# A change to a kernel

A Trainium2 kernel in raw Bass. Each change is traced through the code before it is run; then its result is given, and at the end why.

## The inputs

From the reference program:

~~~python
D_MODEL = 1024
BATCH = 1
SEQ = 256
DEPTH = 1
DEC_BATCH = 1
DEC_SEQ = 64
PAST_LEN = 128
CHUNK = 64
GLA_HEADS = 4
GLA_DK = D_MODEL // 2 // GLA_HEADS
GLA_DV = D_MODEL // GLA_HEADS
GLA_RANK = 16
GLA_GATE_NORM = 16.0
GLA_NORM_EPS = 1e-5
RWKV_HEAD = 64
RWKV_DIM = D_MODEL
RWKV_HEADS = RWKV_DIM // RWKV_HEAD
RWKV_W_RANK = 64
RWKV_A_RANK = 64
RWKV_G_RANK = 128
RWKV_GN_EPS = 64e-5
SSM_INNER = 2 * D_MODEL
SSM_HEADDIM = 64
SSM_HEADS = SSM_INNER // SSM_HEADDIM
SSM_GROUPS = 4
SSM_STATE = 128
SSM_CONV = 4
SSM_CONV_DIM = SSM_INNER + 2 * SSM_GROUPS * SSM_STATE
SSM_NORM_EPS = 1e-5
N_EXPERTS = 64
TOP_K = 8
N_EXPERT_GROUPS = 8
TOPK_GROUPS = 4
D_EXPERT = D_MODEL // 4
D_SHARED = D_EXPERT
ROUTED_SCALE = 2.5
MOE_BLOCK = 256
DN_ALPHA = (2.0 * DEPTH) ** 0.25
DN_BETA = (8.0 * DEPTH) ** -0.25
LN_EPS = 1e-5
N_GATE = 3 * D_MODEL
GLA_PROJ = 2 * GLA_HEADS * GLA_DK + 2 * GLA_HEADS * GLA_DV + GLA_RANK
SSM_PROJ = SSM_INNER + SSM_CONV_DIM + SSM_HEADS
~~~

The reference program's inputs, by name, type and shape:

~~~text
x_prompt: float32 [1, 256, 1024]
x_sample: float32 [1, 64, 1024]
state_gla: float32 [1, 1, 4, 128, 256]
state_rwkv: float32 [1, 1, 16, 64, 64]
state_rwkv_shift: float32 [1, 1, 1, 3328]
state_ssm: float32 [1, 1, 32, 64, 128]
state_ssm_conv: float32 [1, 1, 3, 3072]
ln_in_g: float32 [1024]
ln_in_b: float32 [1024]
w_in: float32 [1, 1024, 14640]
gla_wa2: float32 [1, 16, 512]
gla_ba: float32 [1, 512]
gla_norm_g: float32 [1, 256]
gla_wo: float32 [1, 1024, 1024]
rwkv_mu: float32 [1, 3328]
rwkv_w0: float32 [1, 1024]
rwkv_w2: float32 [1, 64, 1024]
rwkv_a0: float32 [1, 1024]
rwkv_a2: float32 [1, 64, 1024]
rwkv_g2: float32 [1, 128, 1024]
rwkv_k_k: float32 [1, 1024]
rwkv_k_a: float32 [1, 1024]
rwkv_r_k: float32 [1, 16, 64]
rwkv_ln_g: float32 [1, 1024]
rwkv_ln_b: float32 [1, 1024]
rwkv_wo: float32 [1, 1024, 1024]
ssm_conv_w: float32 [1, 4, 3072]
ssm_conv_b: float32 [1, 3072]
ssm_dt_bias: float32 [1, 32]
ssm_a_log: float32 [1, 32]
ssm_d: float32 [1, 32]
ssm_norm_g: float32 [1, 2048]
ssm_wo: float32 [1, 2048, 1024]
w_out: float32 [1, 1024, 1024]
ln1_g: float32 [1, 1024]
ln1_b: float32 [1, 1024]
w_router: float32 [1, 1024, 64]
router_bias: float32 [1, 64]
exp_w1: float32 [1, 64, 1024, 256]
exp_w3: float32 [1, 64, 1024, 256]
exp_w2: float32 [1, 64, 256, 1024]
sh_w1: float32 [1, 1024, 256]
sh_w3: float32 [1, 1024, 256]
sh_w2: float32 [1, 256, 1024]
ln2_g: float32 [1, 1024]
ln2_b: float32 [1, 1024]
~~~

## The kernel

This version passes the check below. Parts that the changes do not touch are left out, as marked.

~~~python
import concourse.bass as bass
from concourse import mybir
from contextlib import ExitStack
FP32 = mybir.dt.float32
I32 = mybir.dt.int32
ALU = mybir.AluOpType
ACT = mybir.ActivationFunctionType
AX = mybir.AxisListType
D = 1024
KT = D // 128
NTOK = 320
TT3 = 3
L = 64
NCH = NTOK // L
NPC = NCH - 1
HIST = 3
CW = HIST + L
T_RW = 0
T_MISC = 26
T_XBC = 27
T_Z = 51
T_GLA = 67
T_GATE = 91
# ... lines 24 to 29 stand in the diff
N_RW = PRE + HEAD_R
N_S0 = N_RW + NCH * FILL
N_SSM = N_S0 + HEAD_S
N_G0 = N_SSM + NCH * FILL_S
N_GLA = N_G0 + HEAD_G
assert N_GLA + NPC * FILL_G == NT and N_S0 >= T_GLA and N_G0 >= T_GATE
V_MU, V_W0, V_A0, V_KK, V_KA, V_RK, V_LNG, V_LNB = 0, 26, 34, 42, 50, 58, 66, 74
V_BA, V_GNG, V_CW, V_CB, V_SNG, V_DSK, V_DTB, V_ALOG, V_TOK8 = 82, 86, 88, 184, 208, 224, 240, 241, 242
NV = 245
C_ID, C_ONE, C_BLK, C_M2, C_ML, C_E, C_RST, C_LH, C_PM, C_SEL, C_TRI, C_IOTA = (
    0, 128, 256, 384, 512, 576, 640, 1152, 1280, 1296, 1328, 1456)
NC = 1456 + NTOK
# ... lines 42 to 44 left out
NE, TOPK, NG, DE = 64, 8, 8, 256
CAP = 64
NP = NE // 2
SENT = NP - 2
NBLK = NTOK // CAP
FETCHED = (6, 11, 16, 21, 26)
SLOTS = NTOK * TOPK
MIX_ORDER = (0, 2, 3, 1)
STEP_ORDER = (0, 2, 1, 3)
MERGE_BANKS = ((0, 1, 2, 2), (3, 5, 4, 4))
def hybrid_layer(nc, io):
    ctx = ExitStack()
    with ctx:
        sems = {}
        def sem(name):
            if name not in sems:
                sems[name] = ctx.enter_context(nc.semaphore(name))
            return sems[name]
        ut = nc.dram_tensor("projected", (NT, 128, NCH, CW), FP32, kind="Internal").ap()
        token_rows = nc.dram_tensor("token_rows", (NTOK, D), FP32, kind="Internal").ap()
        slots = nc.dram_tensor("expert_rows", (SLOTS, D), FP32, kind="Internal").ap()
        PS = ctx.enter_context(nc.psum_tensor("PS", [128, 8, 512], FP32))
        def sb(name, *shape):
            return ctx.enter_context(nc.sbuf_tensor(name, [128, *shape], FP32))
        CON = sb("constants", NC)
        VEC = sb("feature_vectors", NV)
        HISTS = sb("history", NT, 2, HIST)
        H0 = sb("h0", TT3, D)
        H0T = sb("h0T", KT, NTOK)
        REGION = sb("region", 53100 - (NC + NV + NT * 6 + TT3 * D + KT * NTOK))
# ... lines 75 to 77 left out
        at = [0]
# ... lines 79 to 88 left out
        def shaped(v, *shape):
            names = "abcd"[:len(shape)]
            if len(shape) <= 1:
                return v
            return v.rearrange(f"p ({' '.join(names)}) -> p {' '.join(names)}",
                               **{k: s for k, s in zip(names[1:], shape[1:])})
# ... lines 95 to 102 left out
        def bank(b, *shape, n=512):
            return shaped(PS[:, b, 0:n], *shape)
        def split(b, o=0):
            return lambda j: shaped(PS[:, b + j // 4, o:o + 256], 4, L)[:, j % 4]
        def pair(b, o=0):
# ... lines 108 to 110 left out
        def banks(b, k, *shape):
            v = PS[:, b:b + k, :].rearrange("p b n -> p (b n)")
            return shaped(v, *shape)
        WR = take(RING, KT, 128)
        STG = take(RING, NCH, CW)
        OT = take(32, NTOK)
        mixer_base = at[0]
# ... lines 118 to 123 stand in the diff
        PSK, PSI = take(2, 8, L), take(2, 8, L)
        SB, SK = take(8, 2, L), take(8, 2, L)
        PTT = take(8, 2, L)
        SHO, GLAST, GSL = take(2, 26), take(8), take(L)
# ... lines 128 to 134 stand in the diff
        XDT, XET = take(16, L), take(16, L)
        BT2, CT, BTM, CBM = take(4, 2, L), take(4, L), take(4, 128), take(4, L)
        T1, AB, LB, DT, AC, SELL = take(L), take(L), take(L), take(L), take(L), take(32)
# ... lines 138 to 141 left out
        assert at[0] <= REGION.shape[1], at[0]
        SUMS4 = [bank(0 if c == NPC else 3, 4, L, n=256) for c in range(NCH)]
        at[0] = mixer_base
# ... lines 145 to 147 left out
        mixer_end = max(at[0], 24576)
        at[0] = mixer_base
        GT = take(24, NCH, L)
        GTF = GT.rearrange("p t c w -> p t (c w)")
        slot = [[REGION[:, (2 * r + i) * 6144:(2 * r + i) * 6144 + 6144] for i in range(2)] for r in range(3)]
        W13 = [[v[:, 0:4096] for v in pair] for pair in slot]
        W2 = [[v[:, 4096:6144] for v in pair] for pair in slot]
        ROWS = [shaped(REGION[:, (24576 if k < 3 else 0) + k % 3 * 4096:][:, 0:4096], 4, D) for k in range(6)]
        assert mixer_base + 24 * NTOK <= mixer_end
        at[0] = mixer_end
        MG, MTMP, WOUT = take(8, NTOK), take(2, NTOK), take(KT, D)
        assert at[0] <= 36864
        at[0] = 36864
        OH, XE, Y, ACC = take(2, 3, 128), take(KT, 128), take(2, D), take(3, D)
# ... lines 162 to 168 left out
        at[0] = 36864
        WRT, RB, SCO, CHO, TIE3 = take(KT, NE), take(NE), take(3, NE), take(3, NE), take(3, NE)
# ... lines 171 to 186 left out
        def sum_rows(e, k):
# ... lines 188 to 195 left out
            else:
                e.tensor_copy(ROWS[k][64:128, 0, 0:512], rw[:, 0, 512:D])
                e.drain()
                e.tensor_tensor(ACC[:, 2, 0:512], ACC[:, 2, 0:512], ROWS[k][:, 0, 0:512], ALU.add)
# ... lines 200 to 203 left out
        DOWN_BASE = (16 * mixer_loads(3), 192, 192)
        def overflowed(e):
            e.wait_ge(sem("flag"), 1)
# ... lines 207 to 213 stand in the diff
        GBR = REGION[0:16, mixer_base + 2 * D + 48:mixer_base + 2 * D + 176]
        GB = REGION[:, mixer_base + 2 * D + 176:mixer_base + 2 * D + 192]
        EVICTED = 2 * TT3 - 1
        block = ctx.enter_context(nc.Block())
        ENG = 4
        def meet(e, k):
            e.drain().then_inc(sem("phase_over"), 1)
            e.wait_ge(sem("phase_over"), ENG * k)
# ... lines 222 to 230 stand in the diff
                    sp.wait_ge(sem("tile_done"), n - RING + 1)
                sp.dma_start(WR[:, i, :, :], io['w_in'][n, :, :, :]).then_inc(sem(f"weights_in{i}"), 16)
            for i in range(RING):
                weights(0, i, first=True)
            sp.dma_start(CON[:, 128:], io['consts'][:, 128:]).then_inc(sem("consts_in_or_rows_kept"), 16)
            sp.dma_start(VEC[:, :], io['vecs']).then_inc(sem("vectors_in"), 16)
            sp.dma_start(HISTS[:, :, :, :], io['hist']).then_inc(sem("vectors_in"), 16)
            for k in range(2):
                sp.dma_start(LNB[:, k, :], io['lnv'][k:k + 1, :].to_broadcast([128, D])).then_inc(sem("ln_in"), 16)
            for k in range(2):
                sp.dma_start(LORA[64 * k:64 * k + 64], io['small_w'][64 * k:64 * k + 64, k * D:k * D + D]
                             ).then_inc(sem("small_w_in"), 16)
            sp.dma_start(G2, io['small_w'][:, 2 * D:3 * D]).then_inc(sem("small_w_in"), 16)
            def first_rows(a, e):
                for i in range(RING):
                    sp.wait_ge(sem(f"store_done{i}"), 16 * ((e - 1 - i) // RING + 2))
                sp.dma_start(USS[:, 0, a:e], ut[a:e, :, 0, HIST:CW].rearrange("t p w -> p t w")).then_inc(sem("rw_us0"), 16)
# ... lines 248 to 254 stand in the diff
                    weights(m, i)
            first_rows(10, 18)
            for n in range(PRE - RING, N_RW):
                weights(n // RING, n % RING)
            first_rows(18, T_MISC)
            def chunk_rows(c):
# ... lines 261 to 263 left out
                sp.dma_start(USS[:, c % 2], ut[0:26, :, c, HIST:CW].rearrange("t p w -> p t w")).then_inc(sem(f"rw_us{c % 2}"), 16)
# ... lines 265 to 267 left out
            def state_out(s):
                sp.wait_ge(sem("rw_state"), NPC + 1 + s)
                sp.dma_start(io['out_rwkv'][s], SS).then_inc(sem("state_out"), 16)
# ... lines 271 to 275 left out
            for s in range(2):
                sp.dma_start(io['out_shift'][s], SHO[:, s]).then_inc(sem("last_rows_out"), 16)
# ... lines 278 to 286 left out
            sp.dma_start(SS, io['st_rwkv']).then_inc(sem("state_in"), 16)
            fill_weights(NPC, range(RING, FILL))
            def conv_rows(c):
                if c > 0:
                    sp.wait_ge(sem("ss_bcs"), c + 1)
                sp.dma_start(XC, ut[T_XBC:T_XBC + 24, :, c, HIST:CW].rearrange("t p w -> p t w")).then_inc(sem("conv_in"), 16)
            def dt_rows(c):
                sp.wait_ge(sem("rows_free"), c + 1)
                sp.dma_start(UM, ut[T_MISC, :, c, HIST:CW]).then_inc(sem("rows_in"), 16)
# ... lines 296 to 304 left out
            for s in range(2):
                sp.dma_start(io['out_conv'][s], CVO[:, s]).then_inc(sem("last_rows_out"), 16)
# ... lines 307 to 309 left out
            for i in range(RING):
                sp.wait_ge(sem(f"store_done{i}"), 16 * (N_S0 // RING + 1))
            def z_rows(c):
                sp.wait_ge(sem("ss_z_free"), c + 1)
                sp.dma_start(UZ, ut[T_Z:T_Z + 16, :, c, HIST:CW].rearrange("t p w -> p t w")).then_inc(sem("ss_z_in"), 16)
# ... lines 315 to 324 left out
            sp.dma_start(io['out_ssm'][0], SN).then_inc(sem("state_out"), 16)
            sp.wait_ge(sem("state_out"), 48)
            sp.dma_start(SN, io['st_ssm']).then_inc(sem("state_in"), 16)
# ... lines 328 to 330 left out
            sp.dma_start(io['out_ssm'][1], SN).then_inc(sem("state_out"), 16)
            weights((N_GLA - 1) // RING, (N_GLA - 1) % RING)
            sp.wait_ge(sem("phase_over"), ENG * 3)
            sp.dma_start(WA2, io['small_w'][:, 3 * D:3 * D + 512]).then_inc(sem("small_w_in"), 16)
            for i in range(RING):
                sp.wait_ge(sem(f"store_done{i}"), 16 * ((T_GATE - 1 - i) // RING + 2))
            def gla(c):
                sp.wait_ge(sem("rows_free"), c + (NCH + 2))
                sp.dma_start(UA, ut[T_MISC, :, c, HIST:CW]).then_inc(sem("rows_in"), 16)
                sp.wait_ge(sem("gate_silu"), c + NCH)
                sp.dma_start(UG, ut[T_GLA:T_GLA + 24, :, c, HIST:CW].rearrange("t p w -> p t w")).then_inc(sem("rows_in"), 16)
                for f in range(FILL_G if c is not NPC else 0):
                    weights(c * (FILL_G // RING) + (N_GLA + f) // RING, (N_GLA + f) % RING)
            def gla_out(s):
                sp.wait_ge(sem("gl_state"), (NPC if s == 0 else NCH) + 1)
                sp.dma_start(io['out_gla'][s], SG).then_inc(sem("state_out"), 16)
# ... lines 347 to 350 left out
            def mixer_weights(d, q, done):
                sp.wait_ge(sem("tile_done"), done)
                sp.dma_start(WR[:, q, :, :], io['wo'][d, q, :, :, :]).then_inc(sem(f"weights_in{q}"), 16)
# ... lines 354 to 356 left out
            sp.dma_start(SG, io['st_gla']).then_inc(sem("state_in"), 16)
            for k, q in enumerate(MIX_ORDER[:3]):
                mixer_weights(1, q, NT + 1 + k)
            for k in range(2):
                sp.dma_start(LN1[:, k, :], io['lnv'][2 + k:3 + k, :].to_broadcast([128, D])).then_inc(sem("ln_in"), 16)
            gla_out(1)
            sp.wait_ge(sem("phase_over"), ENG * 4)
            for i in range(RING):
                sp.wait_ge(sem(f"store_done{i}"), 16 * ((NT + RING - 1 - i) // RING + 1))
            def gates(d, p):
                for g in range(3):
                    sp.dma_start(GT[:, 8 * g + d, :, :], ut[T_GATE + 8 * g + d, :, :, HIST:CW]).then_inc(sem(f"gates_in{p}"), 16)
# ... lines 369 to 380 left out
            sp.dma_start(WOUT, io['w_out']).then_inc(sem("w_out_in"), 16)
            with sp.Fori(1, 3) as d2:
                for p in range(2):
                    merge_loads(d2 * 2 + p, p)
            merge_loads(6, 0)
# ... lines 386 to 395 stand in the diff
                sp.dma_start(W2[r][i], io['moe_w'][e, :, 4096:6144]).then_inc(sem(DOWN_IN[r]), 16)
            for e in (0, 1, 2, 4, 5, 3):
                if e == 4:
                    sp.wait_ge(sem("w_out_done"), TT3)
                if e == 3:
                    sp.wait_ge(sem("h_ready"), 2 * TT3)
                    for t in range(TT3):
                        w = 128 if t < 2 else 64
                        sp.dma_start(token_rows[t * 128:t * 128 + w, :], H0[0:w, t, :]).then_inc(sem("consts_in_or_rows_kept"), 16)
# ... lines 405 to 416 left out
            for k in range(2):
                sp.dma_start(LN2[:, k, :], io['lnv'][4 + k:5 + k, :].to_broadcast([128, D])).then_inc(sem("ln_in"), 16)
            def rows_in(k):
                t = k // 2
                if k < 4:
                    rows = slots[t * 1024:t * 1024 + 1024, :].rearrange("(p k) d -> p k d", k=8)[:, k % 2 * 4:k % 2 * 4 + 4, :]
                else:
                    rows = slots[2048 + (k - 4) * 256:2304 + (k - 4) * 256, :].rearrange("(p k) d -> p k d", k=4)
                sp.dma_start(ROWS[k][0:128 if k < 4 else 64], rows).then_inc(sem(f"rows_in{k}"), 16)
            sp.wait_ge(sem("pair_done"), SENT)
            sp.wait_ge(sem("rows_out"), SENT + 2)
            for k in range(4):
                if k == 3:
# ... lines 430 to 436 stand in the diff
                    sp.dma_start(slots[a * 128:a * 128 + 128, :], ROWS[0][:, 0, :]).then_inc(sem("slots_zero"), 16)
                sp.wait_ge(sem("slots_zero"), 16 * (SLOTS // 128) * 2)
                with sp.Fori(0, NP) as m:
# ... lines 440 to 447 left out
            for k, t in enumerate((1, 0)):
                sp.wait_ge(sem("scaled"), k + 1)
                sp.dma_start(io['out_y'][t], ACC[:, t, :]).then_inc(sem("y_out"), 16)
            sp.wait_ge(sem("scaled"), TT3)
            for h in range(2):
                sp.dma_start(io['out_y'][2, 0:64, 512 * h:512 * h + 512], head(ACC, h)[:, 2, 0:512]).then_inc(sem("y_out"), 16)
            sp.wait_ge(sem("y_out"), 16 * (TT3 + 1))
        @block.tensor
        def _(pe):
            mm, turned = nc.tensor.matmul, nc.tensor.transpose
            def project_part(m, i, ks):
                n = m * RING + i
                if ks[0] == 0:
                    pe.wait_ge(sem(f"weights_in{i}"), (m + 1) * 16)
                    pe.wait_ge(sem("tile_moved"), n + 1)
                for k in ks:
                    last = mm(PS[:, 6 + i % 2, 0:NTOK], WR[:, i, k, :], H0T[:, k, :], start=(k == 0), stop=(k == KT - 1))
                if ks[-1] == KT - 1:
# ... lines 466 to 471 stand in the diff
                for k in range(KT):
                    last = mm(PS[:, 6 + i, cols], WR[:, i, k, :], H0T[:, k, cols], start=(k == 0), stop=(k == KT - 1))
                return last
            for t in range(2):
                pe.wait_ge(sem("h_ready"), t + 1)
                for k in range(KT):
                    last = turned(bank(2 * t + k // 4, 4, 128)[:, k % 4], H0[:, t, k * 128:k * 128 + 128], ID)
                last.then_inc(sem("h_turned"), 1)
            pe.wait_ge(sem("tile_moved"), 2)
# ... lines 481 to 483 left out
            for k in range(KT):
                last = mm(bank(4 + k // 4, 4, 128)[:, k % 4, 0:64], H0[0:64, 2, k * 128:k * 128 + 128], ID[0:64, 0:64],
# ... lines 486 to 489 left out
            pe.wait_ge(sem("h0T_ready"), EVICTED)
            pe.wait_ge(sem("consts_in_or_rows_kept"), 16)
            for i in range(2):
# ... lines 493 to 501 stand in the diff
                for a in range(4):
                    for j in (a, 4 + a):
                        for x in range(2):
                            last = mm(head(out(j), 1 - x if across and j > 3 else x), head(lhs(j), x), head(rhs(j), x), **kw)
                return last
            def heads_onto(out, lhs, rhs, across, first, end):
                for a in range(4):
                    for j in (a, 4 + a):
                        for x in range(2):
                            last = mm(head(out(j), 1 - x if across and j > 3 else x), head(lhs(j), x), head(rhs(j), x),
                                      start=first and a == 0, stop=end, skip_group_check=True)
# ... lines 513 to 538 left out
            def rwkv(c, ahead):
                def fill(f, ks=range(KT)):
                    project_part(c * (FILL // RING) + (N_RW + f) // RING, (N_RW + f) % RING, ks)
                first, second = range(KT // 2), range(KT // 2, KT)
# ... lines 543 to 553 left out
                for u, lhs in ((w, BIN), (banks(2, 2, 8, 2, L), KIN)):
                    heads(lambda j: u[:, j], lambda j: lhs[:, j], lambda j: AR[:, j], True, **full).then_inc(sem("rw_scores"), 1)
# ... lines 556 to 704 left out
            def gla(c):
# ... lines 706 to 722 left out
                if c is NPC:
                    pe.wait_ge(sem("tile_moved"), NT + 2)
# ... lines 725 to 766 left out
            def merge_part(d, q, b):
                pe.wait_ge(sem(f"weights_in{q}"), d * 16 + 16 * ((NT + RING - 1 - q) // RING + 1))
# ... lines 769 to 771 left out
                last.then_inc(sem("tile_done"), 1)
# ... lines 773 to 791 left out
            for k in range(KT):
                if k == KT - 1:
                    pe.wait_ge(sem("merged"), 8)
                for h in range(2):
# ... lines 796 to 802 stand in the diff
                              start=(k == 0), stop=(k == KT - 1))
                return last
            def turn_rows(t):
                pe.wait_ge(sem("h_ready"), 2 * TT3 - t)
                for k in range(KT):
                    last = turned(bank(2 * t + k // 4, 4, 128)[:, k % 4], H0[:, t, k * 128:k * 128 + 128], ID)
                last.then_inc(sem("h_turned"), 1)
            def logits(t):
                pe.wait_ge(sem("h0T_ready"), EVICTED + TT3 - t)
                for k in range(KT):
                    for q in range(2 if t < 2 else 1):
                        o = t * 128 + 64 * q
                        last = mm(head(PS, q)[:, 2 * t, 0:NE], H0T[:, k, o:o + 64], WRT[:, k, :], start=(k == 0), stop=(k == KT - 1))
                last.then_inc(sem("logits"), 1)
            w13 = shaped(W13[1][1], KT, 512)
            def shared_hidden(f, cols, ks=range(KT)):
                for k in ks:
                    last = mm(PS[:, 4 + f, cols], w13[:, k, f * 128:f * 128 + 128], H0T[:, k, cols],
# ... lines 821 to 824 left out
            turn_rows(2)
            w_out(0, 0)
            turn_rows(1)
# ... lines 828 to 834 stand in the diff
            pe.wait_ge(sem("scores"), 1)
            shared_hidden(0, later)
            turn_rows(0)
# ... lines 838 to 844 left out
            for t in range(TT3):
                for u in range(t + 1):
                    last = mm(PS[:, 3, t * NE:t * NE + NE], TRI if u == t else ONE, CHO[:, u, :], start=(u == 0), stop=(u == t))
            for u in range(TT3):
                last = mm(PS[:, 3, 192:192 + NE], ONE, CHO[:, u, :], start=(u == 0), stop=(u == TT3 - 1))
# ... lines 850 to 893 left out
            def hidden(n, r, loads):
                pe.wait_ge(sem("x_left"), n + 2)
                pe.wait_ge(sem(f"weights_in{r}"), loads * 32 + 16 * mixer_loads(r))
# ... lines 897 to 966 left out
            pe.wait_ge(sem("y_left"), NP + 1)
            pe.wait_ge(sem("y_right"), NP + 1)
# ... lines 969 to 975 stand in the diff
            last.then_inc(sem("tokens"), 1)
            more = overflowed(pe)
# ... lines 978 to 988 left out
        def _(act):
            def a_(out, in_, f, **kw):
                return nc.scalar.activation(out, in_, f, **kw)
            act.dma_start(ID, io['consts'][:, C_ID:C_ID + 128]).then_inc(sem("ident_in"), 16)
            act.dma_start(GBR, io['lnv'][0:2, :].rearrange("r (k f) -> (r k) f", f=128)).then_inc(sem("ident_in"), 16)
# ... lines 994 to 999 left out
            for t in range(TT3):
# ... lines 1001 to 1004 left out
                for k in range(KT if t == 0 else KT // 2):
                    a_(H0T[:, k, t * 128:t * 128 + w], banks(2 * t, 2, KT, 128)[:, k, 0:w], ACT.Identity,
                       scale=GB[:, k:k + 1], bias=GB[:, KT + k:KT + k + 1])
                act.drain().then_inc(sem("h0T_ready"), 1)
                if t == 0:
                    nc.scalar.sem_inc(sem("tile_moved"), 2)
            act.wait_ge(sem("vectors_in"), 32)
            for i in range(RING):
                nc.scalar.sem_inc(sem(f"store_done{i}"), 16)
            def move(m, i):
                n = m * RING + i
                mixed = isinstance(n, int) and T_XBC <= n < T_XBC + 24
                act.wait_ge(sem("tile_done"), n + 1)
                act.wait_ge(sem(f"store_done{i}"), (m + 1) * 16)
                src = bank(6 + i % 2, NCH, L, n=NTOK)
                a_(STG[:, i, 1:NPC, 0:HIST], src[:, 0:NPC - 1, L - HIST:L], ACT.Copy)
                a_(STG[:, i, 0:NCH:NPC, 0:HIST], HISTS[:, n, :, :], ACT.Copy)
                a_(STG[:, i, :, HIST:CW], src, ACT.Copy)
                if mixed:
                    k = n - T_XBC
                    a_(CVO[:, :, k, :], src[:, NPC - 1:NCH, L - HIST:L], ACT.Copy)
                    if k >= RING:
                        act.wait_ge(sem(f"conv_stored{i}"), k // RING * 16)
                    a_(CV[:, i], src, ACT.Identity, scale=VEC[:, V_CW + 72 + k:V_CW + 73 + k], bias=VEC[:, V_CB + k:V_CB + k + 1])
                elif isinstance(n, int) and n < T_MISC:
                    a_(SHO[:, :, n], src[:, NPC - 1:NCH, L - 1], ACT.Copy)
                act.drain().then_inc(sem("tile_moved"), 1)
                if mixed:
                    return
                if isinstance(n, int) and n < T_MISC:
                    act.wait_ge(sem("tile_mixed"), n + 1)
                    act.dma_start(ut[n, :, :, HIST:CW], CV[:, i]).then_inc(sem(f"store_done{i}"), 16)
# ... lines 1037 to 1044 stand in the diff
                act.wait_ge(sem(f"rw_us{c % 2}"), rows_in_at(c))
                us = USS[:, c % 2]
                a_(LOW[0:64, :], us[0:64, 24, :], ACT.Tanh)
                a_(LOW[64:128, :], us[64:128, 24, :], ACT.Copy)
# ... lines 1049 to 1055 left out
            def front_exp(c):
                act.wait_ge(sem("rw_cs"), c + 1)
                a_(G, CS, ACT.Exp, scale=-DECAY)
                a_(GI, CS, ACT.Exp, scale=DECAY)
# ... lines 1060 to 1120 left out
            nc.scalar.sem_inc(sem("ss_bcs"), 1)
# ... lines 1122 to 1206 left out
            def h1_turned(t):
# ... lines 1208 to 1210 left out
                act.drain().then_inc(sem("h0T_ready"), 1)
# ... lines 1212 to 1229 left out
            nc.scalar.sem_inc(sem("x_left"), 1)
# ... lines 1231 to 1266 left out
            act.wait_ge(sem("ln_in"), 96)
# ... lines 1268 to 1272 left out
        def _(dve):
            def tt(out, a, b, op):
                return dve.tensor_tensor(out, a, b, op)
# ... lines 1276 to 1280 left out
            mul, add, sub, mx = ALU.mult, ALU.add, ALU.subtract, ALU.max
            def layer_norm(X, t, g, b, n_ln, BN=BN, MV=MV, RS=RS, w=128, eps=1e-5):
                X, BN, MV, RS, g, b = X[0:w], BN[0:w], MV[0:w], RS[0:w], g[0:w], b[0:w]
# ... lines 1284 to 1300 left out
            def spread(t):
                w = 128 if t < 2 else 64
                for k in range(2):
                    dve.bn_stats(BN[0:w, t, k, :], H0[0:w, t, k * 512:k * 512 + 512])
# ... lines 1305 to 1311 left out
            def centred(t):
                w = 128 if t < 2 else 64
                dve.wait_ge(sem("ln_rstd"), t + 1)
                ts(H0[0:w, t, :], H0[0:w, t, :], MV[0:w, t, 0:1], RS[0:w, t:t + 1], sub, mul)
                dve.drain().then_inc(sem("h_ready"), 1)
# ... lines 1317 to 1331 stand in the diff
                w = 128 if t < 2 else 64
                dve.wait_ge(sem("h_turned"), t + 1)
                for k in range(KT // 2, KT):
# ... lines 1335 to 1340 stand in the diff
                now, out = STG[:, i, :, HIST:CW], CV[:, i]
                dve.wait_ge(sem("tile_moved"), n + 3)
                tt(out, STG[:, i, :, HIST - 1:CW - 1], now, sub)
# ... lines 1344 to 1351 stand in the diff
            b = [bank(k, 8, L) for k in range(6)]
            rows = lambda c, k: USS[:, c % 2, 8 * k:8 * k + 8]
            def convolve(n):
                if not T_XBC <= n < T_XBC + 24:
                    return
                i, k = n % RING, n - T_XBC
                tap = lambda q: VEC[:, V_CW + 24 * q + k:V_CW + 24 * q + k + 1]
                dve.wait_ge(sem("tile_moved"), n + 3)
                for q in range(3):
                    if q:
                        dve.drain()
                    stt(CV[:, i], STG[:, i, :, q:q + L], tap(q), CV[:, i], mul, add)
                dve.drain().then_inc(sem("tile_mixed"), 1)
                nc.vector.sem_inc(sem(f"store_done{i}"), 16)
# ... lines 1366 to 1537 left out
            nc.vector.sem_inc(sem("ss_z_free"), 1)
# ... lines 1539 to 1562 left out
            def ssm(c):
# ... lines 1564 to 1599 left out
                nc.vector.sem_inc(sem("ss_z_free"), 1)
# ... lines 1601 to 1626 left out
            nc.vector.sem_inc(sem("rows_free"), 1)
            nc.vector.sem_inc(sem("gl_out"), 1)
            def gla(c):
# ... lines 1630 to 1638 left out
                flat = lambda x: x.rearrange("p a b -> p (a b)")
# ... lines 1640 to 1652 left out
                nc.vector.sem_inc(sem("rows_free"), 1)
# ... lines 1654 to 1685 left out
            def merge(d, of, done):
                dve.wait_ge(sem("tile_done"), done)
# ... lines 1688 to 1703 left out
            dve.wait_ge(sem("ln_in"), 64)
            dve.memset(SCO, 0.0)
            dve.drain().then_inc(sem("score_room_or_fetch_onehot"), 1)
            def h1(t):
# ... lines 1708 to 1719 left out
                nc.vector.sem_inc(sem("h_ready"), 1)
# ... lines 1721 to 1779 left out
            nc.vector.sem_inc(sem("shared_free"), 2)
# ... lines 1781 to 1810 left out
            for t in range(2):
# ... lines 1812 to 1814 left out
                nc.vector.sem_inc(sem("shared_free"), 1)
# ... lines 1816 to 1820 left out
            nc.vector.sem_inc(sem("shared_free"), 1)
            nc.vector.sem_inc(sem("y_left"), 1)
            nc.vector.sem_inc(sem("y_right"), 1)
            nc.vector.sem_inc(sem("rows_out"), 2)
# ... lines 1825 to 1886 left out
            for n in range(NP):
# ... lines 1888 to 1890 left out
                if n + 2 in FETCHED:
                    nc.vector.sem_inc(sem("onehot"), 1)
# ... lines 1893 to 1943 left out
            dve.wait_ge(sem("ln_in"), 96)
# ... lines 1945 to 1951 left out
            for t in (1, 0, 2):
# ... lines 1953 to 1956 left out
                stt(x, x, MV2[:, t, 0:1], gb[:, 0, :], sub, mul)
                dve.drain()
                if t == 1:
                    dve.wait_ge(sem("ln_rstd"), 2 * TT3 + 2)
                stt(x, x, RS2[:, t:t + 1], gb[:, 1, :], mul, add)
                dve.drain().then_inc(sem("scaled"), 1)
# ... lines 1963 to 1976 stand in the diff
                pool.wait_ge(sem(f"rw_us{c % 2}"), rows_in_at(c))
                ptt(KK, USS[:, c % 2, 8:16], vec(V_KK, 8, L), mul)
                pool.drain()
                ptt(SQ, KK, KK, mul)
                pool.drain().then_inc(sem("rw_sq"), 1)
            def late_out(c):
                pool.wait_ge(sem("rw_rstd"), c + 1)
                ptt(YS, YS, TA, mul)
                pool.drain()
                ptt(YS, YS, vec(V_LNG, 8, L), mul)
                pool.drain()
                ptt(YS, YS, vec(V_LNB, 8, L), add)
                pool.drain()
                ptt(YS, YS, BVL, add)
# ... lines 1991 to 2011 left out
            def store(n):
                if T_XBC <= n < T_XBC + 24:
                    pool.wait_ge(sem("tile_mixed"), n)
                    pool.dma_start(ut[n, :, :, HIST:CW], CV[:, n % RING]).then_inc(sem(f"conv_stored{n % RING}"), 16)
# ... lines 2016 to 2031 left out
            def scatter(m, p, n):
                pool.wait_ge(sem("y_left"), n + 2)
                pool.wait_ge(sem("y_right"), n + 2)
                nc.gpsimd.sem_inc(sem("rows_taken"), 1)
# ... lines 2036 to 2041 left out
                nc.gpsimd.sem_inc(sem("rows_out"), 1)
            pool.wait_ge(sem("slots_zero"), 16 * (SLOTS // 128))
            def fetch_rows(k):
# ... lines 2045 to 2047 left out
                pool.indirect_dma_start(XR, None, token_rows[:, :], bass.IndirectOffsetOnAxis(ap=TOKF[:, k:k + 1], axis=0),
                                        bounds_check=NTOK - 1, oob_is_err=False).then_inc(sem("fetched"), 16)
# ... lines 2050 to 2055 left out
            with pool.If(more > 0):
                pool.wait_ge(sem("tokens"), TT3)
                nc.gpsimd.sem_inc(sem("rows_out"), 2)
# ... lines 2059 to 2113 left out
    for at, name in ((V_MU, 'rwkv_mu'), (V_W0, 'rwkv_w0'), (V_A0, 'rwkv_a0'), (V_KK, 'rwkv_k_k'), (V_KA, 'rwkv_k_a'),
                     (V_RK, 'rwkv_r_k'), (V_LNG, 'rwkv_ln_g'), (V_LNB, 'rwkv_ln_b'), (V_BA, 'gla_ba'),
                     (V_GNG, 'gla_norm_g'), (V_CB, 'ssm_conv_b'), (V_SNG, 'ssm_norm_g')):
# ... lines 2117 to 2143 left out
    a['w_router'] = np.ascontiguousarray(_tiles(g['w_router'], NE)[0])
# ... lines 2145 to 2164 left out
def kernel(**inputs):
# ... lines 2166 to 2171 left out
    io = {k: nc.dram_tensor(k, v.shape, _mybir.dt.from_np(v.dtype), kind="ExternalInput").ap() for k, v in a.items()}
    for n, s in _OUTS:
        io['out_' + n] = nc.dram_tensor('out_' + n, s, _mybir.dt.float32, kind="ExternalOutput").ap()
# ... lines 2175 to 2187 left out
~~~

## The check

Each version is built for the chip and then run in the instruction-level simulator with its race detector on. The run must end, and the outputs must be finite and agree with the reference within bounds. A version can fail by a data race, a semaphore race, a deadlock, NaN or inf, wrong values, a read of memory that it has not written, or a refusal by the build. The simulator fills memory that was never written with NaN and refuses most reads of bytes that still belong to an earlier tile. The race detector takes semaphore waits and drains, with what follows from them, as order. Queue order serves between TensorE's matmuls and transposes, except in the row-tile case below; on another engine it does not order a compute instruction's write after an earlier compute instruction's read, whatever the distance. It also counts as data races, when nothing orders them, two engines on one PSUM bank and 32-partition quadrant, reads included; two matmuls from different row tiles of one tiling mode into one bank and quadrant; and two Pool instructions in which different Q7 cores both read or both write the same 16 partitions, the cores being counted from each operand's start partition. A wait on an engine's compute instruction covers its earlier compute instructions. Most reads of SBUF or PSUM bytes last written under another tensor's name are refused, padding included.

## Change 1, to the kernel above

~~~diff
--- before.py
+++ after.py
@@ -24,6 +24,7 @@
 NT = 115
 RING = 4
 PRE = 28
+PAIRS = (PRE - RING) // 2
 HEAD_R, FILL = 4, 8
 HEAD_S, FILL_S = 4, 4
 HEAD_G, FILL_G = 3, 4
@@ -118,6 +119,7 @@
         USS = take(2, 26, L)
         LOW, GS = take(L), take(L)
         (WS, AS, CS, GP, G, GI, KK, SQ, K2, KA, TA, BQ, BV, YS) = (take(8, L) for _ in range(14))
+        lnb_base = at[0]
         AR = take(8, 2, L)
         BIN, KIN, BTOK, KTOK, TT = (take(8, L) for _ in range(5))
         VS, XS, SAS, SS = (take(8, L) for _ in range(4))
@@ -128,7 +130,18 @@
         GATE, BVL, RN, ZERO = take(8, L), take(8, L), take(8, L), take(D)
         CV, CVO = take(RING, NCH, L), take(2, 24, HIST)
         assert at[0] <= REGION.shape[1], at[0]
+        tail = REGION[:, at[0]:at[0] + 2048]
+        assert at[0] + 2048 <= REGION.shape[1]
         LORA, G2 = (OT[:, 16:].rearrange("p a b -> p (a b)")[:, k * D:k * D + D] for k in range(2))
+        TSUM = shaped(OT[:, 8:16].rearrange("p a b -> p (a b)"), 4, KT // 2, NTOK // 2)
+        spare = OT[:, 16:].rearrange("p a b -> p (a b)")[:, 2 * D:]
+        WSUM = [shaped(v, 4, KT // 2, 128) for v in (spare[:, 0:2048], tail)]
+        H0H = H0T.rearrange("p k (c h w) -> p k h c w", c=NCH, h=2)
+        KH = KT // 2
+        def quad_sum(b):
+            return shaped(PS[:, b, 0:NTOK // 2], NCH, L // 2)
+        def quad_out(i, j):
+            return STG[:, i, :, HIST + 32 * j:HIST + 32 * j + 32]
         at[0] = mixer_base
         XC, UM, UZ = take(24, L), take(L), take(16, L)
         XS_, XD = take(16, L), take(16, L)
@@ -207,7 +220,7 @@
             return e.value_load(FLAG[0:1, 0:1], min_val=0, max_val=1)
         def rows_in_at(c):
             return c // 2 * 16 + (16 if c % 2 else 48)
-        LNB = shaped(REGION[:, mixer_base:mixer_base + 2 * D], 2, D)
+        LNB = shaped(REGION[:, lnb_base:lnb_base + 2 * D], 2, D)
         BN = shaped(REGION[:, mixer_base + 2 * D:mixer_base + 2 * D + 36], 3, 2, 6)
         MV = shaped(REGION[:, mixer_base + 2 * D + 36:mixer_base + 2 * D + 42], 3, 2)
         RS = REGION[:, mixer_base + 2 * D + 42:mixer_base + 2 * D + 45]
@@ -222,9 +235,9 @@
         @block.sync
         def _(sp):
             x = io['x'].rearrange("t p d -> p t d")
-            sp.dma_start(H0[:, 0, :], x[:, 0, :]).then_inc(sem("x_first"), 16)
-            sp.dma_start(H0[:, 1, :], x[:, 1, :]).then_inc(sem("x_rest"), 16)
-            sp.dma_start(H0[0:64, 2, :], x[0:64, 2, :]).then_inc(sem("x_last"), 16)
+            sp.dma_start(H0[:, 0, :], x[:, 0, :]).then_inc(sem("x_first_or_halves_in"), 16)
+            sp.dma_start(H0[:, 1, :], x[:, 1, :]).then_inc(sem("x_rest_or_shared_in"), 16)
+            sp.dma_start(H0[0:64, 2, :], x[0:64, 2, :]).then_inc(sem("x_last_or_router_in"), 16)
             def weights(m, i, first=False):
                 n = m * RING + i
                 if not first:
@@ -248,7 +261,6 @@
             with sp.Fori(1, 4) as m:
                 for i in range(RING):
                     weights(m, i)
-            sp.wait_ge(sem("h_kept"), 1)
             first_rows(0, 10)
             with sp.Fori(4, PRE // RING - 1) as m:
                 for i in range(RING):
@@ -386,10 +398,10 @@
             sp.wait_ge(sem("gates_ready"), 7)
             gates(7, 1)
             merge_weights(7, (1,))
-            sp.dma_start(WRT, io['w_router']).then_inc(sem("router_in"), 16)
-            sp.dma_start(RB, io['router_bias'].to_broadcast([128, NE])).then_inc(sem("router_in"), 16)
+            sp.dma_start(WRT, io['w_router']).then_inc(sem("x_last_or_router_in"), 16)
+            sp.dma_start(RB, io['router_bias'].to_broadcast([128, NE])).then_inc(sem("x_last_or_router_in"), 16)
             sp.wait_ge(sem("merged"), 8)
-            sp.dma_start(slot[1][1], io['moe_w'][NE, :, :]).then_inc(sem("shared_in"), 16)
+            sp.dma_start(slot[1][1], io['moe_w'][NE, :, :]).then_inc(sem("x_rest_or_shared_in"), 16)
             def up_weights(e, r, i):
                 sp.dma_start(W13[r][i], io['moe_w'][e, :, 0:4096]).then_inc(sem(f"weights_in{r}"), 16)
             def down_weights(e, r, i):
@@ -430,7 +442,7 @@
                     sp.wait_ge(sem("pair_done"), SENT + 1)
                 rows_in(k)
             rows = slots[2048:SLOTS, :].rearrange("(p k) d -> p k d", k=4)
-            sp.dma_start(ROWS[4], rows).then_inc(sem("halves_in"), 16)
+            sp.dma_start(ROWS[4], rows).then_inc(sem("x_first_or_halves_in"), 16)
             with sp.If(more > 0):
                 sp.wait_ge(sem("cleared"), 1)
                 for a in range(SLOTS // 128):
@@ -466,6 +478,30 @@
                     last.then_inc(sem("tile_done"), 1)
             def project(m, i):
                 project_part(m, i, range(KT))
+            def project_pair(m, u):
+                pair, a, b = m * 2 + u - 2, 2 * u, 2 * u + 1
+                X, Z, W = (quad_sum(3 * u + x) for x in range(3))
+                def product(out, lhs, rhs, start, freed=False):
+                    for k in range(KH):
+                        last = mm(out, lhs(k), rhs(k), start=start and k == 0, stop=k == KH - 1, skip_group_check=True)
+                        if freed and k < 2:
+                            last.then_inc(sem("tile_done"), 1)
+                    last.then_inc(sem("quad"), 1)
+                for i in (a, b):
+                    pe.wait_ge(sem(f"weights_in{i}"), (m + 1) * 16)
+                pe.wait_ge(sem("quads_out"), pair)
+                product(X, lambda k: WR[:, a, k, :], lambda k: H0H[:, k, 0], True)
+                product(Z, lambda k: WR[:, b, KH + k, :], lambda k: TSUM[:, 3, k], True)
+                pe.wait_ge(sem("weights_summed"), pair + 1)
+                pe.wait_ge(sem("quad_kept"), pair * 4 + 1)
+                product(X, lambda k: WSUM[u][:, 1, k], lambda k: TSUM[:, 1, k], False)
+                pe.wait_ge(sem("quad_kept"), pair * 4 + 2)
+                product(Z, lambda k: WR[:, a, KH + k, :], lambda k: H0H[:, KH + k, 0], True)
+                product(W, lambda k: WSUM[u][:, 0, k], lambda k: TSUM[:, 0, k], True, True)
+                pe.wait_ge(sem("quad_kept"), pair * 4 + 3)
+                product(X, lambda k: WSUM[u][:, 2, k], lambda k: TSUM[:, 2, k], False)
+                pe.wait_ge(sem("quad_kept"), pair * 4 + 4)
+                product(W, lambda k: WSUM[u][:, 3, k], lambda k: H0H[:, KH + k, 1], False)
             pe.wait_ge(sem("ident_in"), 32)
             turned(PS[:, 6, 0:16], GBR, ID[0:16, 0:16]).then_inc(sem("affine_turned_or_fetch_info"), 1)
             def first_part(i, cols):
@@ -493,9 +529,10 @@
                 first_part(i, slice(128, NTOK)).then_inc(sem("tile_done"), 1)
             for i in range(2, RING):
                 project(0, i)
+            pe.wait_ge(sem("token_sums"), 1)
             with pe.Fori(1, PRE // RING) as m:
-                for i in range(RING):
-                    project(m, i)
+                for u in range(2):
+                    project_pair(m, u)
             pe.drain().then_inc(sem("phase_over"), 1)
             full = dict(start=True, stop=True)
             def heads(out, lhs, rhs, across, **kw):
@@ -796,7 +833,7 @@
                     last = mm(head(PS, h)[:, 6 + h, :], MG[:, k, 256:NTOK], WOUT[:, k, h * 512:h * 512 + 512],
                               start=(k == 0), stop=(k == KT - 1))
             last.then_inc(sem("w_out_done"), 1)
-            pe.wait_ge(sem("router_in"), 32)
+            pe.wait_ge(sem("x_last_or_router_in"), 48)
             def w_out(t, h):
                 for k in range(KT):
                     last = mm(PS[:, 2 * t + h, :], MG[:, k, t * 128:t * 128 + 128], WOUT[:, k, h * 512:h * 512 + 512],
@@ -828,7 +865,7 @@
             logits(2)
             w_out(0, 1).then_inc(sem("w_out_done"), 1)
             logits(1)
-            pe.wait_ge(sem("shared_in"), 16)
+            pe.wait_ge(sem("x_rest_or_shared_in"), 32)
             later = slice(128, NTOK)
             shared_hidden(2, later)
             shared_hidden(3, later)
@@ -969,7 +1006,7 @@
             for t in range(2):
                 combine(t, 1, False, True).then_inc(sem("tokens"), 1)
             combine(2, 1)
-            pe.wait_ge(sem("halves_in"), 16)
+            pe.wait_ge(sem("x_first_or_halves_in"), 32)
             for k in range(4):
                 for h in range(2):
                     last = mm(head(PS, h)[:, back[2][h], :], E, ROWS[4][:, k, h * 512:h * 512 + 512], start=False, stop=(k == 3))
@@ -1037,8 +1074,49 @@
                     return
                 act.wait_ge(sem("tile_moved"), n + 3)
                 act.dma_start(ut[n, :, :, :], STG[:, i, :, :]).then_inc(sem(f"store_done{i}"), 16)
-            for n in range(PRE):
+            def keep(p, made, i, j, region):
+                act.wait_ge(sem("quad"), 7 * p + made)
+                a_(quad_out(i, j), region, ACT.Copy)
+                act.drain().then_inc(sem("quad_kept"), 1)
+            def edges(n):
+                i = n % RING
+                act.wait_ge(sem(f"store_done{i}"), (n // RING + 1) * 16)
+                src = STG[:, i, :, HIST:CW]
+                a_(STG[:, i, 1:NPC, 0:HIST], src[:, 0:NPC - 1, L - HIST:L], ACT.Copy)
+                a_(STG[:, i, 0:NCH:NPC, 0:HIST], HISTS[:, n, :, :], ACT.Copy)
+                if n >= T_XBC:
+                    k = n - T_XBC
+                    a_(CVO[:, :, k, :], src[:, NPC - 1:NCH, L - HIST:L], ACT.Copy)
+                    a_(CV[:, i], src, ACT.Identity, scale=VEC[:, V_CW + 72 + k:V_CW + 73 + k], bias=VEC[:, V_CB + k:V_CB + k + 1])
+                elif n < T_MISC:
+                    a_(SHO[:, :, n], src[:, NPC - 1:NCH, L - 1], ACT.Copy)
+            def tile_out(n):
+                i = n % RING
+                if n < T_MISC:
+                    act.wait_ge(sem("tile_mixed"), n + 1)
+                    act.dma_start(ut[n, :, :, HIST:CW], CV[:, i]).then_inc(sem(f"store_done{i}"), 16)
+                elif n < T_XBC:
+                    act.wait_ge(sem("tile_moved"), n + 3)
+                    act.dma_start(ut[n, :, :, :], STG[:, i, :, :]).then_inc(sem(f"store_done{i}"), 16)
+            for n in range(RING):
                 move(n // RING, n % RING)
+            for p in range(PAIRS):
+                u, a, b = p % 2, 2 * (p % 2), 2 * (p % 2) + 1
+                act.wait_ge(sem("tile_mixed"), 2 * p + 2)
+                X, Z, W = (quad_sum(3 * u + x) for x in range(3))
+                keep(p, 1, a, 0, X)
+                keep(p, 2, b, 0, Z)
+                if p > 0:
+                    for n in (RING + 2 * p - 2, RING + 2 * p - 1):
+                        tile_out(n)
+                keep(p, 3, a, 1, X)
+                keep(p, 5, b, 1, W)
+                act.wait_ge(sem("quads_out"), p + 2)
+                for n in (RING + 2 * p, RING + 2 * p + 1):
+                    edges(n)
+                act.drain().then_inc(sem("tile_moved"), 2)
+            for n in range(PRE - 2, PRE):
+                tile_out(n)
             meet(act, 1)
             b = [bank(k, 8, L) for k in range(6)]
             def front_low(c):
@@ -1317,15 +1395,15 @@
             dve.memset(RS, 1.0)
             dve.memset(H0[64:128, 2, :], 0.0)
             dve.drain()
-            dve.wait_ge(sem("x_first"), 16)
+            dve.wait_ge(sem("x_first_or_halves_in"), 16)
             spread(0)
             dve.wait_ge(sem("affine_turned_or_fetch_info"), 1)
             dve.tensor_copy(GB, PS[:, 6, 0:16])
             centred(0)
-            dve.wait_ge(sem("x_rest"), 16)
+            dve.wait_ge(sem("x_rest_or_shared_in"), 16)
             spread(1)
             centred(1)
-            dve.wait_ge(sem("x_last"), 16)
+            dve.wait_ge(sem("x_last_or_router_in"), 16)
             spread(2)
             centred(2)
             for t in range(1, TT3):
@@ -1335,6 +1413,14 @@
                     ts(H0T[:, k, t * 128:t * 128 + w], banks(2 * t, 2, KT, 128)[:, k, 0:w], GB[:, k:k + 1],
                        GB[:, KT + k:KT + k + 1], mul, add)
                 dve.drain().then_inc(sem("h0T_ready"), 1)
+            dve.wait_ge(sem("h0T_ready"), EVICTED)
+            for out, x, y in ((0, H0H[:, 0:KH, 1], H0H[:, 0:KH, 0]), (2, H0H[:, KH:, 1], H0H[:, 0:KH, 1]),
+                              (1, H0H[:, KH:, 1], TSUM[:, 0]), (3, H0H[:, KH:, 0], TSUM[:, 1])):
+                tt(TSUM[:, out].rearrange("p k (c w) -> p k c w", c=NCH), x, y if out in (0, 2) else
+                   y.rearrange("p k (c w) -> p k c w", c=NCH), sub)
+                dve.drain()
+            nc.vector.sem_inc(sem("token_sums"), 1)
+            nc.vector.sem_inc(sem("quads_out"), 1)
             dve.wait_ge(sem("vectors_in"), 32)
             def shift(n):
                 i = n % RING
@@ -1344,8 +1430,25 @@
                 dve.drain()
                 stt(out, out, VEC[:, V_MU + n:V_MU + n + 1], now, mul, add)
                 dve.drain().then_inc(sem("tile_mixed"), 1)
-            for n in range(T_MISC):
+            def quads(p):
+                u, a, b = p % 2, 2 * (p % 2), 2 * (p % 2) + 1
+                X, Z, W = (quad_sum(3 * u + x) for x in range(3))
+                dve.wait_ge(sem("quad"), 7 * p + 4)
+                dve.wait_ge(sem("quad_kept"), 4 * p + 1)
+                tt(quad_out(a, 0), quad_out(a, 0), Z, add)
+                dve.wait_ge(sem("quad"), 7 * p + 6)
+                dve.wait_ge(sem("quad_kept"), 4 * p + 4)
+                for j in range(2):
+                    tt(quad_out(b, j), quad_out(b, j), X, add)
+                dve.wait_ge(sem("quad"), 7 * p + 7)
+                tt(quad_out(a, 1), quad_out(a, 1), W, add)
+                dve.drain().then_inc(sem("quads_out"), 1)
+            for n in range(RING):
                 shift(n)
+            for p in range(PAIRS):
+                quads(p)
+                for n in range(RING + 2 * p, min(RING + 2 * p + 2, T_MISC)):
+                    shift(n)
             meet(dve, 1)
             nc.vector.sem_inc(sem("rw_state"), 1)
             dve.wait_ge(sem("consts_in_or_rows_kept"), 16)
@@ -1963,14 +2066,34 @@
         @block.gpsimd
         def _(pool):
             ptt, mul, add, sub = pool.tensor_tensor, ALU.mult, ALU.add, ALU.subtract
-            pool.wait_ge(sem("h0T_ready"), EVICTED)
-            pool.wait_ge(sem("ln_in"), 32)
-            for k, op in ((0, mul), (1, add)):
-                for t in range(TT3):
-                    w = 128 if t < 2 else 64
-                    ptt(H0[0:w, t, :], H0[0:w, t, :], LNB[0:w, k, :], op)
+            flat = lambda x: x.rearrange("p a b -> p (a b)")
+            def weight_sums(p):
+                u, a, b = p % 2, 2 * (p % 2), 2 * (p % 2) + 1
+                S1, S2, S3, S4 = (flat(WSUM[u][:, x]) for x in range(4))
+                A11, A12, A21, A22 = (flat(WR[:, i, k * KH:k * KH + KH, :]) for i in (a, b) for k in range(2))
+                for i in (a, b):
+                    pool.wait_ge(sem(f"weights_in{i}"), (p // 2 + 2) * 16)
+                if p > 1:
+                    pool.wait_ge(sem("quad"), 7 * p - 7)
+                ptt(S1, A21, A22, add)
+                ptt(S3, A11, A21, sub)
                 pool.drain()
-            nc.gpsimd.sem_inc(sem("h_kept"), 1)
+                ptt(S2, S1, A11, sub)
+                pool.drain()
+                ptt(S4, A12, S2, sub)
+                pool.drain().then_inc(sem("weights_summed"), 1)
+            def keep_rows(t, k):
+                w = 128 if t < 2 else 64
+                ptt(H0[0:w, t, :], H0[0:w, t, :], LNB[0:w, k, :], add if k else mul)
+                pool.drain()
+            kept = [(t, k) for k in range(2) for t in range(TT3)]
+            for p in range(PAIRS):
+                weight_sums(p)
+                if p == 1:
+                    pool.wait_ge(sem("h0T_ready"), EVICTED)
+                    pool.wait_ge(sem("ln_in"), 32)
+                if 0 < p <= len(kept):
+                    keep_rows(*kept[p - 1])
             meet(pool, 1)
             nc.gpsimd.sem_inc(sem("rows_free"), 1)
             def front_squares(c):
~~~

### Trace

**1. The hunks.**
- `PAIRS` = (28-4)//2 = 12.
- `lnb_base` marks the point before `AR`. `LNB` moves there from `mixer_base`.
- New views: `tail`, `TSUM` (OT rows 8 to 15), `spare` and `WSUM` (OT from row 16, plus `tail`), `H0H`, `quad_sum`, `quad_out`.
- SP: the x loads share semaphores with `halves_in`, `shared_in` and `router_in`. The `h_kept` wait goes.
- PE: `project_pair` on banks 0 to 5, with `quad` and two `tile_done` per pair.
- Act: `keep`, `edges`, `tile_out` and a pair loop, with `quad_kept` and `tile_moved` by 2.
- DVE: token sums, `quads`, `quads_out`.
- Pool: `weight_sums`, with `keep_rows` interleaved.

**2. Space.**
- REGION = 53100-(1776+245+690+3072+2560) = 44757 words.
- WR 4096, STG 1340 and OT 10240 give `mixer_base` 15676, if `take` is dense and starts there. Its lines are left out.
- USS 3328, LOW and GS 128, and fourteen 512s give `lnb_base` 26300.
- AR 1024, 2560, 2048, PSK/PSI 2048, SB/SK 2048, PTT 1024, the small 124, 2560, then CV/CVO 1424 end at 41160. With `tail` that is 43208, which fits.
- TSUM: 4·4·160 = 2560 = 8·320. Spare: 5120-2048 = 3072, of which 2048 is used, clear of LORA and G2.

**3. Does the moved LNB free the USS load?** `first_rows` writes USS[:,0], words 0 to 1663 of the mixer area. BN starts at 2048. LNB is now 26300 to 28347, exactly AR, BIN and KIN. Their printed uses come after `meet`, and Pool finishes `keep_rows` before `meet(pool, 1)`. Dropping the wait is therefore sound.

**4. The algebra.**
- A11, A12 are tile a's K halves and A21, A22 tile b's. B is indexed by K half and token half.
- TSUM: 0 = B12-B11; 2 = B22-B12; 1 = B22-TSUM0; 3 = B21-TSUM1. A drain follows each, so TSUM0 and TSUM1 are complete when read.
- Pool: S1 = A21+A22, S3 = A11-A21, S2 = S1-A11, S4 = A12-S2, with drains before S2 and S4.
- X first holds A11·B11, kept into (a,0). Z holds A22·TSUM3, kept into (b,0). X gains S2·TSUM1, kept into (a,1). Z restarts as A12·B21. W = S1·TSUM0, kept into (b,1). X gains S3·TSUM2. W gains S4·B22.
- DVE adds Z to (a,0), X to both b halves and W to (a,1). These are the Winograd sums: C11 = M1+M2, C12 = M1+M6+M5+M3, C21 = M1+M6+M7 plus A22·TSUM3, C22 = M1+M6+M7+M5. The signs agree because TSUM3 is B21-T2.

**5. Accumulating onto X after `stop`.** The Trainium skill's PSUM page says `last_mm` has no effect and a matmul without `first_mm` adds where the bit is set. Each bank holds one live group, so no other start clears bits. The second Z start overwrites after the copy.

**6. Bank exclusion between engines.**
- Pair p makes quad values 7p+1 to 7p+7. Act reads X at 7p+1, and PE's next X write waits `pair * 4 + 1`. Act reads Z at 7p+2, and Z's restart waits +2. X at 7p+3 against +3; W at 7p+5 against +4.
- DVE reads Z at 7p+4, which PE reaches only after kept +2. It reads X at 7p+6 (after +3) and W at 7p+7 (after +4).
- Reuse of the same u: PE pair p waits `quads_out` p. DVE starts at 1, so pair 2 needs pair 0 done and pair 11 needs pair 9. Pair 0 waits `token_sums`, itself after EVICTED = 5, so the transposes have left banks 0 to 5.

**7. STG overwritten early?** `keep` writes STG before `edges` waits for the store. Stores below tile 26 read CV, not STG. STG readers of tiles 2p and 2p+1 are DVE's shifts, covered by `tile_mixed` 2p+2 (24 at p=11, of 26). Act's own reads end at a drain. DVE rewrites CV only after `tile_moved`, which follows the `store_done` waits in `edges`. At n=27 the wait is 112, the seed plus six stores, the last being tile 23.

**8. Trips of Act and DVE.**
- p=0: shifts 0 to 3 run first, `quads(0)` gives quads_out 2, Act needs 2, tile_moved becomes 8, and shift(5) needs 8.
- p=5: tile_out(12), (13) need tile_mixed 13 and 14, given by shifts that follow quads(4) and precede quads(5). There is no circle.
- p=11: tile_out(24), (25) need 25 and 26; shifts stop at 25. At the end tile 26 waits 29 of 30, and 27 stores nothing here, as `move` did.

**9. SP progress.** `first_rows(0, 10)` needs tile 9's store, issued by Act in p=3 after two keeps of tiles 10 and 11; weights through 15 are already issued. Tile 17's store comes in p=7, needing tiles 18 and 19, loaded with m=4. Tile 25's comes in p=11, with tiles 26 and 27 loaded before. Weight 31 needs tile_done 28 = 4+24. Nothing blocks.

**10. Are WR and WSUM freed too soon?** `tile_done` rises in W's first product, after all PE uses of WR. Pool's reads precede `weights_summed`, which PE awaited. WSUM reuse waits 7p-7, all seven products of pair p-2. Pool's weight wait at p=0 is 32, the second load of the slot.

**11. Merged semaphores and operands.**
- The counts are 16 then 32 for x_first and x_rest, and 16 then 48 for x_last with two router loads. The later loads lie phases after the early waits. Any old name in unprinted lines cannot be checked.
- DVE adds take one PSUM input. Pool operands are SBUF, starting at partition 0. TSUM adds have three free dimensions.
- Two build questions stay open. A matmul has a [5,32] output against a flat 160-element rhs: equal counts, shapes differing. And `act.drain().then_inc(..., 2)`: the skill's overview speaks of compute increments of 1, though the passing code uses `sem_inc` of 2. No printed line refuses either.

**12. Weighing.** No ordering, value or space fault was found. The riskiest new access is X being rewritten while Act and DVE read it, closed by the `quad_kept` wait for `pair * 4 + 1` and by `pe.wait_ge(sem("quad_kept"), pair * 4 + 3)` together with `pe.wait_ge(sem("quads_out"), pair)`. The residual doubt is a build check on operand shapes or increments. The forecast is that the version should pass.

Verdict before the run: it passes the check (chance of passing: 77 in 100).

### Result

The version passed the check.

## Why change 1 passed

A near version failed with a data race:

~~~text
PsumBankConflict: PSUM bank conflict (core 0): DVE READ(PS) and the earlier PE WRITE(PS) both use PSUM bank 1, partitions 0-31, and nothing orders them: the earlier instruction is PE instruction #85 and engine DVE is only synchronized with PE instructions through #81.
Prior Instruction I-1138 :  PE Matmult out=[dt.float32@PS_set+672:[[4096, 128], [1, 160]]] in=[dt.float32@region_set+10396:[[44757, 128], [1, 160]], dt.float32@region_set+1920:[[44757, 128], [1, 128]]] start_tensor_calc=False stop_tensor_calc=True tile_size=(128, 128) tile_position=(0, 0)  update:S[quad]++1
[cut]
~~~

From that version to this one (the hunks that bear on the fault; 2 others are left out):

~~~diff
--- before.py
+++ after.py
@@ -140,6 +139,6 @@
         H0H = H0T.rearrange("p k (c h w) -> p k h c w", c=NCH, h=2)
         KH = KT // 2
-        def part(b, r):
-            return shaped(PS[:, b, r * 160:r * 160 + 160], NCH, L // 2)
+        def quad_sum(b):
+            return shaped(PS[:, b, 0:NTOK // 2], NCH, L // 2)
         def quad_out(i, j):
             return STG[:, i, :, HIST + 32 * j:HIST + 32 * j + 32]
@@ -482,25 +481,26 @@
             def project_pair(m, u):
                 pair, a, b = m * 2 + u - 2, 2 * u, 2 * u + 1
-                first, second = range(KH), range(KH, KT)
-                X, Z, Y, W = part(3 * u, 0), part(3 * u + 1, 0), part(3 * u + 1, 1), part(3 * u + 2, 0)
-                def product(out, lhs, rhs, start, stop, freed=False):
+                X, Z, W = (quad_sum(3 * u + x) for x in range(3))
+                def product(out, lhs, rhs, start, freed=False):
                     for k in range(KH):
-                        last = mm(out, lhs(k), rhs(k), start=start and k == 0, stop=stop and k == KH - 1, skip_group_check=True)
-                        if freed and k == 0:
+                        last = mm(out, lhs(k), rhs(k), start=start and k == 0, stop=k == KH - 1, skip_group_check=True)
+                        if freed and k < 2:
                             last.then_inc(sem("tile_done"), 1)
-                    return last
-                pe.wait_ge(sem(f"weights_in{a}"), (m + 1) * 16)
+                    last.then_inc(sem("quad"), 1)
+                for i in (a, b):
+                    pe.wait_ge(sem(f"weights_in{i}"), (m + 1) * 16)
                 pe.wait_ge(sem("quads_out"), pair)
-                product(X, lambda k: WR[:, a, k, :], lambda k: H0H[:, k, 0], True, False).then_inc(sem("quad"), 1)
-                product(Z, lambda k: WR[:, a, KH + k, :], lambda k: H0H[:, KH + k, 0], True, True).then_inc(sem("quad"), 1)
+                product(X, lambda k: WR[:, a, k, :], lambda k: H0H[:, k, 0], True)
+                product(Z, lambda k: WR[:, b, KH + k, :], lambda k: TSUM[:, 3, k], True)
                 pe.wait_ge(sem("weights_summed"), pair + 1)
-                product(Y, lambda k: WR[:, b, KH + k, :], lambda k: TSUM[:, 3, k], False, True, True).then_inc(sem("quad"), 1)
                 pe.wait_ge(sem("quad_kept"), pair * 4 + 1)
-                product(X, lambda k: WSUM[u][:, 1, k], lambda k: TSUM[:, 1, k], False, False, True).then_inc(sem("quad"), 1)
-                product(W, lambda k: WSUM[u][:, 0, k], lambda k: TSUM[:, 0, k], True, False).then_inc(sem("quad"), 1)
+                product(X, lambda k: WSUM[u][:, 1, k], lambda k: TSUM[:, 1, k], False)
+                pe.wait_ge(sem("quad_kept"), pair * 4 + 2)
+                product(Z, lambda k: WR[:, a, KH + k, :], lambda k: H0H[:, KH + k, 0], True)
+                product(W, lambda k: WSUM[u][:, 0, k], lambda k: TSUM[:, 0, k], True, True)
                 pe.wait_ge(sem("quad_kept"), pair * 4 + 3)
-                product(X, lambda k: WSUM[u][:, 2, k], lambda k: TSUM[:, 2, k], False, True).then_inc(sem("quad"), 1)
+                product(X, lambda k: WSUM[u][:, 2, k], lambda k: TSUM[:, 2, k], False)
                 pe.wait_ge(sem("quad_kept"), pair * 4 + 4)
-                product(W, lambda k: WSUM[u][:, 3, k], lambda k: H0H[:, KH + k, 1], False, True).then_inc(sem("quad"), 1)
+                product(W, lambda k: WSUM[u][:, 3, k], lambda k: H0H[:, KH + k, 1], False)
             pe.wait_ge(sem("ident_in"), 32)
             turned(PS[:, 6, 0:16], GBR, ID[0:16, 0:16]).then_inc(sem("affine_turned_or_fetch_info"), 1)
@@ -1104,11 +1104,12 @@
                 u, a, b = p % 2, 2 * (p % 2), 2 * (p % 2) + 1
                 act.wait_ge(sem("tile_mixed"), 2 * p + 2)
-                keep(p, 1, a, 0, part(3 * u, 0))
+                X, Z, W = (quad_sum(3 * u + x) for x in range(3))
+                keep(p, 1, a, 0, X)
+                keep(p, 2, b, 0, Z)
                 if p > 0:
                     for n in (RING + 2 * p - 2, RING + 2 * p - 1):
                         tile_out(n)
-                keep(p, 3, b, 0, part(3 * u + 1, 1))
-                keep(p, 4, a, 1, part(3 * u, 0))
-                keep(p, 5, b, 1, part(3 * u + 2, 0))
+                keep(p, 3, a, 1, X)
+                keep(p, 5, b, 1, W)
                 act.wait_ge(sem("quads_out"), p + 2)
                 for n in (RING + 2 * p, RING + 2 * p + 1):
@@ -1432,6 +1433,6 @@
             def quads(p):
                 u, a, b = p % 2, 2 * (p % 2), 2 * (p % 2) + 1
-                X, Z, W = part(3 * u, 0), part(3 * u + 1, 0), part(3 * u + 2, 0)
-                dve.wait_ge(sem("quad"), 7 * p + 2)
+                X, Z, W = (quad_sum(3 * u + x) for x in range(3))
+                dve.wait_ge(sem("quad"), 7 * p + 4)
                 dve.wait_ge(sem("quad_kept"), 4 * p + 1)
                 tt(quad_out(a, 0), quad_out(a, 0), Z, add)
~~~

The new scheme breaks most easily at bank `3u+1`: DVE adds Z out of PSUM while PE goes on multiplying. Here that bank belongs to Z alone. PE writes it twice, A22·TSUM3 and then A12·B21, and the second waits `pe.wait_ge(sem("quad_kept"), pair * 4 + 2)`, after Act's copy. DVE reads only after `dve.wait_ge(sem("quad"), 7 * p + 4)`, the end of the second product. The next write to the bank is pair p+2's, behind `pe.wait_ge(sem("quads_out"), pair)`.

In the near version Y, `part(3 * u + 1, 1)`, shared the bank with Z. DVE waited only for `7 * p + 2`, Z's end, while PE issued Y next without waiting for that read. The message names that write: `PS_set+672` is 512+160, bank 1 at column 160, with weights at 1920 = 1024+7·128, that is `WR[:, b, KH + 3, :]` with b = 1, against DVE's read of bank 1. The columns are disjoint, but the checker counts bank and quadrant. The Trainium skill's PSUM page gives the same rule and measures such pairings as raising the error.

The accumulation survives because each bank has one live group.

On a chip. No chip run of this version is shown, and a pass in the simulator leaves that open.

The trace in hindsight. The forecast was right. Step 6 decided it: it gave every shared bank its wait, including "DVE reads Z at 7p+4", exactly the threshold the near version lacked. Recounted: 44757 and 15676 agree with the code, and 26300, 41160 and 43208 with the sums; pair 11 needs pair 9 done; tile_moved ends at 30; the wait at tile 27 is 112.

The result settles step 11's doubts for build and simulator: the output shape, the drain increment of 2, and old semaphore names in those unprinted lines that the run executed. Step 2 assumed `take` is dense, and step 3 relied on printed uses of AR, BIN and KIN only; both rested on left-out lines.

To carry over. When partial products are packed into PSUM while another engine reads finished ones, check for each read that every later matmul into the same bank and quadrant waits for it, or that the read waits for that matmul, whatever the columns.
